# A change to a kernel

A Trainium2 kernel in Tile for eight cores. Each change is traced through the code before it is run; then its result is given, and at the end why.

## The inputs

From the reference program:

~~~python
D_MODEL = 2048
BATCH = 1
SEQ = 512
DEPTH = 1
CHUNK = 64
Q_BLOCK = 128
HEAD_DIM = 128
N_HEADS_DIFF = D_MODEL // 256
DIFF_QK_DIM = HEAD_DIM // 2
N_HEADS_FOX = D_MODEL // 256
WIDTH_DIFF = N_HEADS_DIFF * HEAD_DIM
WIDTH_FOX = N_HEADS_FOX * HEAD_DIM
D_IN_PROJ = 3 * WIDTH_DIFF + 3 * WIDTH_FOX + N_HEADS_FOX
D_FF = 4 * D_MODEL
EPS = 1e-6
OFF_QA = WIDTH_DIFF
OFF_KA = 2 * WIDTH_DIFF
OFF_VA = 3 * WIDTH_DIFF
OFF_QB = 3 * WIDTH_DIFF + WIDTH_FOX
OFF_KB = 3 * WIDTH_DIFF + 2 * WIDTH_FOX
OFF_VB = 3 * WIDTH_DIFF + 3 * WIDTH_FOX
kernel_name = "hybrid_diff_fox_gated_block"
_drawn_inputs = setup_float32
def setup_float32(seed: int = 0) -> dict:
    key = jax.random.key(0)
    ks = jax.random.split(key, 24)
    f32 = jnp.float32
    def dense(k, fan_in, fan_out):
        return jax.random.normal(k, (DEPTH, fan_in, fan_out), f32) * fan_in ** -0.5
    def gain(k, n):
        return 1.0 + 0.05 * jax.random.normal(k, (DEPTH, n), f32)
    def small(k, n, scale=0.01):
        return scale * jax.random.normal(k, (DEPTH, n), f32)
    return {
        "x": jax.random.normal(ks[0], (BATCH, SEQ, D_MODEL), f32),
        "norm_mix": gain(ks[1], D_MODEL),
        "w_in": dense(ks[2], D_MODEL, D_IN_PROJ),
        "b_forget": 2.0 + 0.5 * jax.random.normal(ks[3], (DEPTH, N_HEADS_FOX), f32),
        "qnorm_diff": gain(ks[4], DIFF_QK_DIM),
        "knorm_diff": gain(ks[5], DIFF_QK_DIM),
        "lambda_q1": small(ks[6], DIFF_QK_DIM, 0.1),
        "lambda_k1": small(ks[7], DIFF_QK_DIM, 0.1),
        "lambda_q2": small(ks[8], DIFF_QK_DIM, 0.1),
        "lambda_k2": small(ks[9], DIFF_QK_DIM, 0.1),
        "subln_diff": gain(ks[10], HEAD_DIM),
        "qnorm_fox": gain(ks[11], HEAD_DIM),
        "knorm_fox": gain(ks[12], HEAD_DIM),
        "w_branch_diff": dense(ks[13], WIDTH_DIFF, D_MODEL),
        "w_branch_fox": dense(ks[14], WIDTH_FOX, D_MODEL),
        "w_gate": dense(ks[15], D_MODEL, 2 * D_MODEL),
        "b_gate": small(ks[16], 2 * D_MODEL),
        "w_out": dense(ks[17], D_MODEL, D_MODEL),
        "norm_mlp": gain(ks[18], D_MODEL),
        "w_mlp_up": dense(ks[19], D_MODEL, D_FF),
        "w_mlp_down": dense(ks[20], D_FF, D_MODEL),
    }
def setup_float32(seed=0):
    import zlib
    import numpy as np
    out = dict(_drawn_inputs(seed))
    spreads = {}
    factors = {'qnorm_diff': 3.07,
     'lambda_q1': 132.872,
     'lambda_k2': 166.166,
     'qnorm_fox': 6.37,
     'knorm_fox': 7.322,
     'b_gate': 24.169,
     'lambda_k1': 4.879}
    for name, (base, spread) in spreads.items():
        noise = np.random.default_rng([zlib.crc32(name.encode()), seed]).standard_normal(out[name].shape)
        drawn = base * np.exp(spread * noise) if base else spread * noise
        out[name] = __import__('jax').numpy.asarray(drawn.astype(out[name].dtype))
    for name, factor in factors.items():
        out[name] = (out[name] * factor).astype(out[name].dtype)
    return out
def setup_inputs():
    return {k: jnp.asarray(v).astype(jnp.bfloat16) for k, v in setup_float32(0).items()}
~~~

## The kernel

This version passes the check below. Lines that stand in the diff are not repeated here, as marked.

~~~python
import heapq
from concourse import mybir
import concourse.bass as bass
from concourse.masks import make_identity
ALL = [list(range(8))]
BF = mybir.dt.bfloat16
F32 = mybir.dt.float32
ALU = mybir.AluOpType
AF = mybir.ActivationFunctionType
AX = mybir.AxisListType
EPS = 1e-6
NEG = -1.0e30
SYNC = mybir.DependencyInfo(mybir.DependencyClass.Sync, mybir.DependencyReason.DATA)
def input_shard_spec():
    c = ("core_a", "core_b", "hbm")
    return {
        "x": (None, None, c),
        "norm_mix": (None, c),
        "norm_mlp": (None, c),
        "w_branch_diff": (None, None, c),
        "w_branch_fox": (None, None, c),
        "w_out": (None, None, c),
        "w_mlp_up": (None, None, c),
        "w_mlp_down": (None, c, None),
    }
class Pipe:
    def __init__(self):
# ... lines 28 to 35 stand in the diff
            ready, _, gen = heapq.heappop(self.heap)
            self.now = max(self.now, ready)
            r = next(gen, None)
            if r is not None:
                self.now += r[0]
                self.add(gen, r[1])
    def mm(self, cost, fn):
        self.step(self.now)
        fn()
        self.now += cost
def kernel(tc, ins, outs):
    nc = tc.nc
    ET = mybir.EngineType
    with (
        tc.manual_schedule(engines={ET.PE, ET.DVE, ET.Activation, ET.Pool, ET.SP}),
        tc.sbuf_pool(name="big", bufs=1) as big,
        tc.sbuf_pool(name="cst", bufs=1) as cst,
        tc.sbuf_pool(name="wk", bufs=1) as wk,
        tc.psum_pool(name="ps", bufs=1) as ps,
    ):
        emit(tc, nc, ins, outs[0], big, cst, wk, ps)
def emit(tc, nc, ins, out, big, cst, wk, ps):
    V, A, P, T, S = nc.vector, nc.scalar, nc.gpsimd, nc.tensor, nc.sync
    def after(inst, earlier):
        tc.add_manual_dep(inst.ins, earlier.ins.name, SYNC, reason="load order")
    w_d = big.tile([128, 16, 385], BF, name="w_d", offset=0)
    w_f = big.tile([128, 16, 384], BF, name="w_f", offset=12320)
    wg = [big.tile([128, 16, 256], BF, name=f"wg{i}", offset=24608 + 8192 * i) for i in range(2)]
    hT = big.tile([128, 8, 2, 512], BF, name="hT", offset=40992)
    orv = [[big.tile([128, 8, 256], BF, name=f"orv{b}{h}", offset=57376 + 4096 * (2 * b + h)) for h in range(2)] for b in range(2)]
    mrv = [[big.tile([128, 8, 256], BF, name=f"mrv{h}{m}", offset=73760 + 4096 * (2 * h + m)) for m in range(2)] for h in range(2)]
    wb = big.tile([128, 16, 256], BF, name="wb", offset=90144)
    wo = big.tile([128, 16, 256], BF, name="wo", offset=98336)
    wu = big.tile([128, 16, 1024], BF, name="wu", offset=106528)
    def psa(nm):
        return ps.tile([128, 512], F32, name=nm, tag="a", bufs=4)
    def pstr(nm):
        return ps.tile([128, 1024], BF, name=nm, tag="tr", bufs=2)
    def pspv(nm):
        return ps.tile([128, 512], F32, name=nm, tag="pv", bufs=2)
    def gather(cc, sem, dst, src, pat="R p f -> S p R f"):
        inc = cc.remote_dma_broadcast_einops(dst, src, remote_sem=sem, repeat=pat)
        cc.wait_inc(sem, inc, acquire=[dst])
    xn = cst.tile([128, 4, 256], BF, name="xn")
    small = cst.tile([128, 2], BF, name="small")
    xsrc = ins["x"][0].rearrange("(t p) c -> p t c", p=128)
    A.dma_start(out=xn[:, 0:2, :], in_=xsrc[:, 0:2, :])
    A.dma_start(out=small[:], in_=ins["norm_mix"][0].rearrange("(k p) -> p k", p=128))
    A.dma_start(out=xn[:, 2:4, :], in_=xsrc[:, 2:4, :])
    pid = nc.sync.partition_id()
    pidv = nc.vector.partition_id()
    wgsrc = ins["w_gate"][0].rearrange("(k p) c -> p k c", p=128)
    def load_gate(b, k0, k1):
# ... lines 89 to 94 stand in the diff
    c1 = tc.collective(
        replica_groups=ALL,
        shared_outs=[ssr[:], hT[:]] + [o[:] for b in orv for o in b] + [m[:] for h in mrv for m in h],
        sems=13,
    )
    cc = c1.__enter__()
    sems = list(cc.sems)
    ones = cst.tile([128, 128], F32, name="ones")
    P.memset(ones[:], 1.0)
    onesb = cst.tile([128, 128], BF, name="onesb")
    P.memset(onesb[:], 1.0)
    expo = cst.tile([128, 4], F32, name="expo")
    P.memset(expo[:], -0.5)
    E = cst.tile([128, 512], F32, name="E")
    P.iota(E[:], pattern=[[1, 512]], base=-384, channel_multiplier=-1, allow_small_or_imprecise_dtypes=True)
    g1 = cst.tile([128, 2], F32, name="g1")
    V.tensor_copy(out=g1[:], in_=small[:])
    warm = psa("warm")
    def warmup(n):
        for _ in range(n):
            T.matmul(warm[:, 0:128], lhsT=ident[:], rhs=ident[:], start=True, stop=True)
    warmup(12)
    xT = cst.tile([128, 2, 512], BF, name="xT")
# ... lines 118 to 138 stand in the diff
    warmup(16)
    chain = []
    def load(o, i, depth=3):
        d = S.dma_start(out=o, in_=i)
        if len(chain) >= depth:
# ... lines 144 to 180 stand in the diff
        chain.append(d)
    load(wb[:, 0:8, :], ins["w_branch_diff"][0].rearrange("(k p) c -> p k c", p=128))
    load(wb[:, 8:16, :], ins["w_branch_fox"][0].rearrange("(k p) c -> p k c", p=128))
    wosrc = ins["w_out"][0].rearrange("(k p) c -> p k c", p=128)
    for k0 in (0, 8):
        load(wo[:, k0 : k0 + 8, :], wosrc[:, k0 : k0 + 8, :])
    wusrc = ins["w_mlp_up"][0].rearrange("(k p) c -> p k c", p=128)
    def load_up(k0):
        return load(wu[:, k0 : k0 + 2, :], wusrc[:, k0 : k0 + 2, :], depth=2)
    for k0 in range(0, 10, 2):
        load_up(k0)
    M = cst.tile([128, 128], BF, name="M")
    P.memset(M[:], 0.0)
    P.affine_select(out=M[:], in_=M[:], pattern=[[-1, 128]], compare_op=ALU.is_ge, fill=NEG, base=0, channel_multiplier=1)
    U = cst.tile([128, 128], F32, name="U")
    P.memset(U[:], -1.0)
    P.affine_select(out=U[:], in_=U[:], pattern=[[1, 128]], compare_op=ALU.is_ge, fill=0.0, base=0, channel_multiplier=-1)
    sl8 = cst.tile([128, 8], F32, name="sl8")
    for h in range(8):
        P.memset(sl8[:, h : h + 1], 2.0 ** -(h + 1))
    nsl = cst.tile([128, 1], F32, name="nsl")
    V.tensor_copy(out=nsl[:], in_=sl8[:, bass.ds(pidv, 1)])
    A.activation(out=E[:], in_=E[:], func=AF.Abs, scale=nsl[:])
    V.tensor_scalar(out=E[:], in0=E[:], scalar1=-1.0, scalar2=None, op0=ALU.mult)
    V.memset(E[0:64, 448:512], NEG)
    vx = cst.tile([128, 4], F32, name="vx")
    V.tensor_reduce(out=vx[:], in_=ssr[:].rearrange("p r t -> p t r"), axis=AX.X, op=ALU.add)
    V.tensor_scalar(out=vx[:], in0=vx[:], scalar1=1.0 / 2048, scalar2=EPS, op0=ALU.mult, op1=ALU.add)
    r1 = cst.tile([128, 4], F32, name="r1")
    P.tensor_tensor(out=r1[:], in0=vx[:], in1=expo[:], op=ALU.pow)
    evx = cst.tile([128, 4], F32, name="evx")
    V.tensor_scalar(out=evx[:], in0=vx[:], scalar1=EPS, scalar2=None, op0=ALU.mult)
    rhb = cst.tile([128, 4], BF, name="rhb")
# ... lines 214 to 220 stand in the diff
    gz = [cst.tile([128, 2, 2, 256], F32, name=f"gz{m}") for m in range(2)]
    def gate_evac(b, m, pg):
        V.tensor_tensor(out=gz[m][:, :, b, :], in0=pg[:].rearrange("p (h f) -> p h f", h=2), in1=R1[:].rearrange("p (h f) -> p h f", h=2), op=ALU.mult)
    pg = [psa(f"pgd{m}") for m in range(2)]
    for t in range(4):
        for k0, k1 in ((0, 8), (8, 16)) if t == 0 else ((0, 16),):
            for m in range(2):
                for k in range(k0, k1):
                    T.matmul(pg[m][:, t * 128 : (t + 1) * 128], lhsT=wg[0][:, k, m * 128 : (m + 1) * 128], rhs=hT[:, k // 2, k % 2, t * 128 : (t + 1) * 128], start=(k == 0), stop=(k == 15))
    pR = pspv("pR")
    for j in range(2):
        T.matmul(pR[:], lhsT=onesb[:], rhs=rd[:, j].rearrange("p t f -> p (t f)"), start=(j == 0), stop=(j == 1))
    A.copy(out=R1[:], in_=pR[:])
    for m in range(2):
        gate_evac(0, m, pg[m])
    sf = cst.tile([128, 12], F32, name="sf")
    V.tensor_copy(out=sf[:], in_=sm2[:])
    gq = cst.tile([128, 2], F32, name="gq")
    V.tensor_scalar(out=gq[:, 0:1], in0=sf[:, 0:1], scalar1=sf[:, 1:2], scalar2=64.0**-0.5, op0=ALU.mult, op1=ALU.mult)
    V.tensor_scalar(out=gq[:, 1:2], in0=sf[:, 2:3], scalar1=sf[:, 3:4], scalar2=128.0**-0.5, op0=ALU.mult, op1=ALU.mult)
    gsub = cst.tile([128, 1], F32, name="gsub")
    V.tensor_scalar(out=gsub[:], in0=sf[:, 4:5], scalar1=0.8, scalar2=None, op0=ALU.mult)
    hb = cst.tile([128, 4], F32, name="hb")
    V.tensor_scalar(out=hb[:], in0=sf[:, 8:12], scalar1=0.5, scalar2=None, op0=ALU.mult)
    lsum = cst.tile([128, 2], F32, name="lsum")
    ljunk = wk.tile([128, 64], F32, name="ljunk")
    for j in range(2):
        V.tensor_tensor_reduce(out=ljunk[:], in0=lamv[:, 2 * j, :], in1=lamv[:, 2 * j + 1, :], scale=1.0, scalar=0.0, op0=ALU.mult, op1=ALU.add, accum_out=lsum[:, j : j + 1])
    lexp = cst.tile([128, 2], F32, name="lexp")
    A.activation(out=lexp[:], in_=lsum[:], func=AF.Exp)
    neglam = cst.tile([128, 1], F32, name="neglam")
    V.tensor_scalar(out=neglam[:], in0=lexp[:, 1:2], scalar1=lexp[:, 0:1], scalar2=-0.2, op0=ALU.subtract, op1=ALU.add)
    kT = [cst.tile([128, 512], BF, name=f"kT{b}") for b in range(2)]
    vv = [[cst.tile([128, 128], BF, name=f"v{b}{t}") for t in range(4)] for b in range(2)]
    os_ = [[cst.tile([128, 256], BF, name=f"os{b}{h}") for h in range(2)] for b in range(2)]
# ... lines 256 to 267 stand in the diff
        A.activation(out=ya[:], in_=ya[:], func=AF.Exp, scale=-1.0)
        A.activation(out=ya[:], in_=ya[:], func=AF.Ln, bias=1.0)
        lf = wk.tile([128, 4], F32, name="lf")
        V.scalar_tensor_tensor(out=lf[:], in0=y[:], scalar=0.0, in1=ya[:], op0=ALU.min, op1=ALU.subtract)
        nx = wk.tile([128, 4], F32, name="nx")
# ... lines 273 to 287 stand in the diff
        sq = wk.tile([128, 256], F32, name="sq", bufs=2)
        A.activation(out=sq[:], in_=pq[:, 0:256], func=AF.Square, scale=float(w) ** -0.5)
# ... lines 290 to 334 stand in the diff
        pT = wk.tile([128, 512], BF, name="pT", bufs=2)
        if b == 0:
# ... lines 337 to 360 stand in the diff
        if b == 0:
# ... lines 362 to 368 stand in the diff
                d = load_up(k0)
# ... lines 370 to 375 stand in the diff
                if b == 0 or gf_done[m]:
                    tanh(b, m)
        tanhs_on.append(1)
    def tanh(b, m):
        g = gz[m][:, :, b, :]
        A.activation(out=g, in_=g, func=AF.Tanh, bias=hb[:, 2 * b + m : 2 * b + m + 1], scale=0.5)
    tanhs_on = []
    gf_done = [False, False]
    pipe = Pipe()
    for pair in range(2):
        pq = [psa(f"pqd{2 * pair + i}") for i in range(2)]
        for k in range(16):
            for i in range(2):
# ... lines 389 to 407 stand in the diff
    ms = [[wk.tile([128, 256], BF, name=f"ms{h}{m}") for m in range(2)] for h in range(2)]
    pb = {}
    def branch(h, m, b):
        if b == 0:
            pb[h, m] = psa(f"pb{h}{m}")
        for k in range(8):
            pipe.mm(131, lambda: T.matmul(pb[h, m][:, b * 256 : (b + 1) * 256], lhsT=wb[:, 8 * b + k, m * 128 : (m + 1) * 128], rhs=orv[b][h][:, k, :], start=(k == 0), stop=(k == 7)))
    for h in range(2):
        for m in range(2):
            branch(h, m, 0)
    pipe.step()
    for h in range(2):
        for m in range(2):
            branch(h, m, 1)
            gm = big.tile([128, 512], F32, name=f"gm{h}{m}", offset=32800 + 2048 * m)
            V.scalar_tensor_tensor(out=gm[:], in0=gz[m][:, h, :, :].rearrange("p b f -> p (b f)"), scalar=1.0, in1=pb[h, m][:], op0=ALU.add, op1=ALU.mult)
            V.tensor_tensor(out=ms[h][m][:], in0=gm[:, 0:256], in1=gm[:, 256:512], op=ALU.add)
            gather(cc, sems.pop(0), mrv[h][m][:], ms[h][m][:])
    c1.__exit__(None, None, None)
    xrv = [[big.tile([128, 8, 256], BF, name=f"xrv{h}{m}", offset=40992 + 4096 * (2 * h + m)) for m in range(2)] for h in range(2)]
    ssr2 = cst.tile([128, 8, 4], F32, name="ssr2")
    c2 = tc.collective(replica_groups=ALL, shared_outs=[x[:] for h in xrv for x in h] + [ssr2[:]], sems=5)
    cc = c2.__enter__()
    sems = list(cc.sems)
    x2T = cst.tile([128, 2, 512], BF, name="x2T")
    sq2 = big.tile([128, 2, 512], BF, name="sq2", offset=94240)
    xs = [[wk.tile([128, 256], BF, name=f"xs{h}{m}") for m in range(2)] for h in range(2)]
    for h in range(2):
        pw = [psa(f"pw{h}{m}") for m in range(2)]
        for mk in range(2):
            for m in range(2):
                for k in range(8):
                    T.matmul(pw[m][:, 0:256], lhsT=wo[:, 2 * k + mk, m * 128 : (m + 1) * 128], rhs=mrv[h][mk][:, k, :], start=(mk == 0 and k == 0), stop=(mk == 1 and k == 7))
        for m in range(2):
            po = pw[m]
            x2 = x2T[:, m, h * 256 : (h + 1) * 256]
            V.scalar_tensor_tensor(out=x2, in0=po[:, 0:256], scalar=0.5, in1=xT[:, m, h * 256 : (h + 1) * 256], op0=ALU.mult, op1=ALU.add)
            V.tensor_scalar(out=xs[h][m][:], in0=x2, scalar1=sf[:, 6 + m : 7 + m], scalar2=None, op0=ALU.mult)
            gather(cc, sems.pop(0), xrv[h][m][:], xs[h][m][:])
            A.activation(out=sq2[:, m, h * 256 : (h + 1) * 256], in_=x2, func=AF.Square)
    u = big.tile([128, 8, 512], BF, name="u", offset=32800)
# ... lines 449 to 455 stand in the diff
            pu = psa(f"pu{h}{mp}")
            for j in range(2):
                m = 2 * mp + j
                for mk in range(2):
                    for k in range(8):
                        mm = T.matmul(pu[:, j * 256 : (j + 1) * 256], lhsT=wu[:, 2 * k + mk, m * 128 : (m + 1) * 128], rhs=xrv[h][mk][:, k, :], start=(mk == 0 and k == 0), stop=(mk == 1 and k == 7))
            rl = big.tile([128, 2, 256], F32, name=f"rl{h}{mp}", offset=90144 + 2048 * (mp % 2))
            A.activation(out=rl[:], in_=pu[:].rearrange("p (j f) -> p j f", j=2), func=AF.Relu)
            V.tensor_tensor(out=u[:, 2 * mp : 2 * mp + 2, h * 256 : (h + 1) * 256], in0=rl[:], in1=rl[:], op=ALU.mult)
            if h == 0 and mp == 1:
                for k in range(8):
                    d = load(wdn[k][:], wdsrc[:, k, :])
                    if k == 0:
                        after(d, mm)
                pss = pspv("pss")
                for t in range(4):
                    for m in range(2):
                        T.matmul(pss[:, t : t + 1], lhsT=sq2[:, m, t * 128 : (t + 1) * 128], rhs=onesb[:, 0:1], start=(m == 0), stop=(m == 1))
# ... lines 474 to 492 stand in the diff
        off = 4096 * t + 1024 * q0
        arv.append(big.tile([128, 8, w], BF, name=f"arv{i}", offset=57376 + off))
# ... lines 495 to 528 stand in the diff
            if i > 0:
                finish(i - 1)
        finish(np_ - 1)
~~~

## The check

Each version is built for the chip and then run in the instruction-level simulator with its race detector on. The run must end, and the outputs must be finite and agree with the reference within bounds. A version can fail by a data race, a semaphore race, a deadlock, NaN or inf, wrong values, a read of memory that it has not written, or a refusal by the build. The simulator fills memory that was never written with NaN and refuses most reads of bytes that still belong to an earlier tile. Tile gives a tile its slot at its first write; tiles of one tag take their slots in the order in which the code first writes them, while other ready work may be reordered; a deadlock over slots is found when the kernel is built.

## Change 1, to the kernel above

~~~diff
--- before.py
+++ after.py
@@ -28,8 +28,12 @@
         self.now = 0.0
         self.heap = []
         self.n = 0
-    def add(self, gen, delay):
-        heapq.heappush(self.heap, (self.now + delay, self.n, gen))
+        self.free = {"A": 0.0, "D": 0.0, "P": 0.0}
+    def op(self, e, cost, t):
+        self.free[e] = max(self.free[e], t) + cost
+        return self.free[e] + 130
+    def add(self, gen, ready=None):
+        heapq.heappush(self.heap, (self.now if ready is None else ready, self.n, gen))
         self.n += 1
     def step(self, until=None):
         while self.heap and (until is None or self.heap[0][0] <= until):
@@ -89,6 +93,8 @@
         return S.dma_start(out=wg[b][:, k0:k1, :], in_=wgsrc[:, k0:k1, bass.ds(pid * 256 + 2048 * b, 256)])
     load_gate(0, 0, 4)
     load_gate(0, 4, 8)
+    wfl = ins["w_in"][0].rearrange("(k p) c -> p k c", p=128)
+    S.dma_start(out=w_d[:, :, 384:385], in_=wfl[:, :, bass.ds(pid + 6144, 1)])
     ident = cst.tile([128, 128], BF, name="ident")
     make_identity(nc, ident[:])
     ssr = cst.tile([128, 8, 4], F32, name="ssr")
@@ -118,21 +124,17 @@
     hs = [wk.tile([128, 2, 128], BF, name=f"hs{t}") for t in range(4)]
     ss = cst.tile([128, 4], F32, name="ss")
     junk = wk.tile([128, 256], F32, name="junk")
-    pth = pstr("pth")
+    pth = [ps.tile([128, 1024], BF, name=f"pth{t}", tag="tr" if t < 2 else "pv", bufs=2) for t in range(4)]
+    hops = []
     for t in range(4):
         for k in range(2):
-            T.transpose(pth[:, (2 * t + k) * 128 : (2 * t + k + 1) * 128], xn[:, t, k * 128 : (k + 1) * 128], ident[:])
-    hops = []
+            T.transpose(pth[t][:, k * 128 : (k + 1) * 128], xn[:, t, k * 128 : (k + 1) * 128], ident[:])
+        hops.append(V.tensor_tensor(out=hs[t][:], in0=pth[t][:, 0:256].rearrange("p (k f) -> p k f", k=2), in1=g1[:].unsqueeze(2).to_broadcast([128, 2, 128]), op=ALU.mult))
+        gather(cc, sems.pop(0), hT[:, :, :, t * 128 : (t + 1) * 128], hs[t][:], "R p k f -> S p R k f")
+        sq_last = A.activation(out=junk[:], in_=xn[:, t, :], func=AF.Square, accum_out=ss[:, t : t + 1])
+    gather(cc, sems.pop(0), ssr[:], ss[:])
     for t in range(4):
-        hops.append(V.tensor_scalar(out=hs[t][:, 0, :], in0=pth[:, t * 256 : t * 256 + 128], scalar1=g1[:, 0:1], scalar2=None, op0=ALU.mult))
-        A.activation(out=hs[t][:, 1, :], in_=pth[:, t * 256 + 128 : t * 256 + 256], func=AF.Copy, scale=g1[:, 1:2])
-        gather(cc, sems.pop(0), hT[:, :, :, t * 128 : (t + 1) * 128], hs[t][:], "R p k f -> S p R k f")
-        if t % 2 == 0:
-            V.tensor_tensor_reduce(out=junk[:], in0=xn[:, t, :], in1=xn[:, t, :], scale=1.0, scalar=0.0, op0=ALU.mult, op1=ALU.add, accum_out=ss[:, t : t + 1])
-        else:
-            A.activation(out=junk[:], in_=xn[:, t, :], func=AF.Square, accum_out=ss[:, t : t + 1])
-    gather(cc, sems.pop(0), ssr[:], ss[:])
-    V.tensor_copy(out=xT[:].rearrange("p k (t f) -> p t k f", t=4), in_=pth[:].rearrange("p (t k f) -> p t k f", t=4, k=2))
+        V.tensor_copy(out=xT[:, :, t * 128 : (t + 1) * 128], in_=pth[t][:, 0:256].rearrange("p (k f) -> p k f", k=2))
     for k0 in (8, 12):
         d = load_gate(0, k0, k0 + 4)
         after(d, hops[0])
@@ -144,37 +146,33 @@
             after(d, chain[-depth])
         chain.append(d)
         return d
-    wfl = ins["w_in"][0].rearrange("(k p) c -> p k c", p=128)
     sm2 = cst.tile([128, 12], BF, name="sm2")
     lamv = cst.tile([128, 4, 64], BF, name="lamv")
     def col(name):
         return ins[name][0].rearrange("(p o) -> p o", o=1)
     bgs = ins["b_gate"][0].rearrange("(b k p) -> p b k", p=128, b=2)
+    for j, nm in ((0, "qnorm_diff"), (1, "knorm_diff")):
+        A.dma_start(out=sm2[0:64, j : j + 1], in_=col(nm))
+        A.dma_start(out=sm2[64:128, j : j + 1], in_=col(nm))
+    for j, nm in ((2, "qnorm_fox"), (3, "knorm_fox"), (4, "subln_diff")):
+        A.dma_start(out=sm2[:, j : j + 1], in_=col(nm))
+    for j, nm in enumerate(("lambda_q1", "lambda_k1", "lambda_q2", "lambda_k2")):
+        A.dma_start(out=lamv[:, j, :], in_=ins[nm].broadcast_to([128, 64]))
+    A.dma_start(out=sm2[:, 6:8], in_=ins["norm_mlp"][0].rearrange("(k p) -> p k", p=128))
     little = [(sm2[:, 5:6], lambda: ins["b_forget"][:, bass.ds(pid, 1)].broadcast_to([128, 1]))]
-    for j, nm in ((0, "qnorm_diff"), (1, "knorm_diff")):
-        little.append((sm2[0:64, j : j + 1], lambda nm=nm: col(nm)))
-        little.append((sm2[64:128, j : j + 1], lambda nm=nm: col(nm)))
-    for j, nm in ((2, "qnorm_fox"), (3, "knorm_fox"), (4, "subln_diff")):
-        little.append((sm2[:, j : j + 1], lambda nm=nm: col(nm)))
-    for j, nm in enumerate(("lambda_q1", "lambda_k1", "lambda_q2", "lambda_k2")):
-        little.append((lamv[:, j, :], lambda nm=nm: ins[nm].broadcast_to([128, 64])))
-    little.append((sm2[:, 6:8], lambda: ins["norm_mlp"][0].rearrange("(k p) -> p k", p=128)))
     for b in range(2):
         little.append((sm2[:, 8 + 2 * b : 10 + 2 * b], lambda b=b: bgs[:, b, bass.ds(pid * 2, 2)]))
-    d = load(w_d[:, :, 384:385], wfl[:, :, bass.ds(pid + 6144, 1)])
-    after(d, hops[3])
     for k0 in range(0, 16, 4):
         for s in range(3):
-            load(w_d[:, k0 : k0 + 4, s * 128 : (s + 1) * 128], wfl[:, k0 : k0 + 4, bass.ds(pid * 128 + 1024 * s, 128)], depth=5)
+            d = load(w_d[:, k0 : k0 + 4, s * 128 : (s + 1) * 128], wfl[:, k0 : k0 + 4, bass.ds(pid * 128 + 1024 * s, 128)], depth=5)
+            if len(chain) == 1:
+                after(d, hops[3])
             if k0 > 0 and little:
                 o, i = little.pop(0)
                 S.dma_start(out=o, in_=i())
     for k0 in (0, 8):
         for s in range(3):
             load(w_f[:, k0 : k0 + 8, s * 128 : (s + 1) * 128], wfl[:, k0 : k0 + 8, bass.ds(pid * 128 + 3072 + 1024 * s, 128)])
-            if little:
-                o, i = little.pop(0)
-                S.dma_start(out=o, in_=i())
     for k0 in (0, 8):
         d = load_gate(1, k0, k0 + 8)
         after(d, chain[-3])
@@ -214,7 +212,7 @@
     V.tensor_copy(out=rhb[:], in_=r1[:])
     rlo = cst.tile([128, 4], F32, name="rlo")
     V.tensor_tensor(out=rlo[:], in0=r1[:], in1=rhb[:], op=ALU.subtract)
-    rd = wk.tile([128, 2, 4, 128], BF, name="rd")
+    rd = wk.tile([128, 2, 4, 128], BF, name="rd", tag="rd", bufs=1)
     for j, r in enumerate((rhb, rlo)):
         V.tensor_tensor(out=rd[:, j], in0=ident[:].unsqueeze(1).to_broadcast([128, 4, 128]), in1=r[:].unsqueeze(2).to_broadcast([128, 4, 128]), op=ALU.mult)
     R1 = cst.tile([128, 512], F32, name="R1")
@@ -256,12 +254,13 @@
     cb = cst.tile([128, 512], F32, name="cb")
     osem = {(b, h): sems.pop(0) for b in range(2) for h in range(2)}
     def softmax(lg, bias, n, p, s):
-        nl = wk.tile([128, 512], F32, name="nl", bufs=3)
-        nm = wk.tile([128, 1], F32, name="nm", bufs=3)
+        nl = wk.tile([128, 512], F32, name="nl", bufs=2)
+        nm = wk.tile([128, 1], F32, name="nm", bufs=4)
         V.tensor_tensor_reduce(out=nl[:, 0:n], in0=lg, in1=bias, scale=-1.0, scalar=3.0e38, op0=ALU.add, op1=ALU.min, accum_out=nm[:])
         A.activation(out=p, in_=nl[:, 0:n], func=AF.Exp, bias=nm[:], scale=-1.0, accum_out=s)
     y = cst.tile([128, 4], F32, name="y")
     cb_done = []
+    pv = [1, 1]
     def forget():
         ya = wk.tile([128, 4], F32, name="ya")
         A.activation(out=ya[:], in_=y[:], func=AF.Abs)
@@ -273,15 +272,21 @@
         V.memset(nx[:, 0:1], 0.0)
         for t in range(1, 4):
             V.tensor_tensor(out=nx[:, t : t + 1], in0=nx[:, t - 1 : t], in1=lf[:, t - 1 : t], op=ALU.subtract)
-        ul = wk.tile([128, 512], F32, name="ul")
+        ul = wk.tile([128, 512], F32, name="ul", tag="rd", bufs=1)
         for t in range(4):
             V.tensor_scalar(out=ul[:, t * 128 : (t + 1) * 128], in0=U[:], scalar1=lf[:, t : t + 1], scalar2=nx[:, t : t + 1], op0=ALU.mult, op1=ALU.add)
-        yield 0, 5500
+        x = pipe.op("A", 1600, pipe.op("A", 200, pipe.now))
+        x = pipe.op("D", 1500, x)
+        pipe.free["A"] += 1280
+        yield 0, x + 40
+        while not pv:
+            yield 0, pipe.now + 200
         pc = pspv("pcum")
         T.matmul(pc[:], lhsT=ones[:], rhs=ul[:], start=True, stop=True)
         A.copy(out=cb[:], in_=pc[:])
+        pipe.op("A", 480, pipe.now + 1200)
         cb_done.append(1)
-        yield 1050, 0
+        yield 1050, pipe.now
     def attention(b, t, pq):
         n = (t + 1) * 128
         ns, w = (4, 64) if b == 0 else (2, 128)
@@ -290,45 +295,61 @@
         A.activation(out=vv[b][t][:], in_=pq[:, 256:384], func=AF.Copy, scale=r1[:, t : t + 1])
         if b == 0:
             V.tensor_scalar(out=y[:, t : t + 1], in0=pq[:, 384:385], scalar1=r1[:, t : t + 1], scalar2=sf[:, 5:6], op0=ALU.mult, op1=ALU.add)
-        s4 = wk.tile([128, 4], F32, name="s4", bufs=2)
+        s4 = wk.tile([128, 4], F32, name="s4", bufs=6)
         V.tensor_reduce(out=s4[:, 0:ns], in_=sq[:].rearrange("p (s w) -> p s w", s=ns), axis=AX.X, op=ALU.add)
         V.tensor_scalar(out=s4[:, 0:ns], in0=s4[:, 0:ns], scalar1=evx[:, t : t + 1], scalar2=None, op0=ALU.add)
-        rs = wk.tile([128, 4], F32, name="rs", bufs=2)
+        rs = wk.tile([128, 4], F32, name="rs", bufs=6)
         P.tensor_tensor(out=rs[:, 0:ns], in0=s4[:, 0:ns], in1=expo[:, 0:ns], op=ALU.pow)
-        qk = wk.tile([128, 256], BF, name="qk", bufs=2)
+        x = pipe.op("A", 260, pipe.now + 190)
+        pipe.op("A", 250, x)
+        if b == 0:
+            pipe.op("D", 190, pipe.now + 190)
+        x = pipe.op("D", 130, pipe.op("D", 340, x))
+        yield 0, pipe.op("P", 350 + 160 * ns, x)
+        qk = wk.tile([128, 256], BF, name="qk", bufs=3)
         V.tensor_tensor(out=qk[:].rearrange("p (s w) -> p s w", s=ns), in0=pq[:, 0:256].rearrange("p (s w) -> p s w", s=ns), in1=rs[:, 0:ns].unsqueeze(2).to_broadcast([128, ns, w]), op=ALU.mult)
-        yield 0, 2400
+        yield 0, pipe.op("D", 340, pipe.now) + 40
         pt = pstr(f"ptq{b}{t}")
         for j in range(2):
             T.transpose(pt[:, j * 128 : (j + 1) * 128], qk[:, j * 128 : (j + 1) * 128], ident[:])
         qT = wk.tile([128, 128], BF, name="qT", bufs=3)
         V.tensor_scalar(out=qT[:], in0=pt[:, 0:128], scalar1=gq[:, b : b + 1], scalar2=None, op0=ALU.mult)
         A.copy(out=kT[b][:, t * 128 : (t + 1) * 128], in_=pt[:, 128:256])
-        yield 130, 800
+        x = pipe.now + 330
+        yield 130, max(pipe.op("D", 190, x), pipe.op("A", 160, x)) + 40
         while b == 1 and not cb_done:
-            yield 0, 300
-        s = wk.tile([128, 2], F32, name="s", bufs=2)
-        rc = wk.tile([128, 2], F32, name="rc", bufs=3)
+            yield 0, pipe.now + 300
+        s = wk.tile([128, 2], F32, name="s", bufs=6)
+        rc = wk.tile([128, 2], F32, name="rc", bufs=6)
         if b == 0:
             p = wk.tile([128, 2, 512], BF, name="p", bufs=2)
             for i in range(2):
                 lg = psa(f"lg{t}{i}")
                 T.matmul(lg[:, 0:n], lhsT=qT[64 * i : 64 * i + 64, :], rhs=kT[0][64 * i : 64 * i + 64, 0:n], start=True, stop=True)
                 softmax(lg[:, 0:n], E[:, 384 - 128 * t : 512], n, p[:, i, 0:n], s[:, i : i + 1])
+            x = pipe.now
+            for i in range(2):
+                x = max(x, pipe.now + (i + 1) * n / 1.95) + 190
+                x = pipe.op("D", 90 + 1.04 * n, x)
+                x2 = pipe.op("A", 280 + 0.83 * n, x)
+                x = pipe.now
+            yield 2 * n / 1.95, x2
             V.reciprocal(out=rc[:], in_=s[:])
-            c = wk.tile([128, 1], F32, name="c", bufs=2)
+            c = wk.tile([128, 1], F32, name="c", bufs=6)
             V.tensor_scalar(out=c[:], in0=rc[:, 1:2], scalar1=s[:, 0:1], scalar2=neglam[:], op0=ALU.mult, op1=ALU.mult)
             pc = wk.tile([128, 512], BF, name="pc", bufs=2)
             V.scalar_tensor_tensor(out=pc[:, 0:n], in0=p[:, 1, 0:n], scalar=c[:], in1=p[:, 0, 0:n], op0=ALU.mult, op1=ALU.add)
-            yield n / 1.95, 1400 + 3.2 * n
+            yield 0, pipe.op("D", 530 + 1.04 * n, pipe.now) + 40
         else:
             pc = wk.tile([128, 512], BF, name="pf", bufs=2)
             lg = psa(f"lf{t}")
             T.matmul(lg[:, 0:n], lhsT=qT[:], rhs=kT[1][:, 0:n], start=True, stop=False)
             T.matmul(lg[:, n - 128 : n], lhsT=ident[:], rhs=M[:], start=False, stop=True)
             softmax(lg[:, 0:n], cb[:, 0:n], n, pc[:, 0:n], s[:, 0:1])
+            x = pipe.op("A", 280 + 0.83 * n, pipe.op("D", 90 + 1.04 * n, pipe.now + n / 1.95 + 260))
+            yield n / 1.95 + 66, x + 40
             V.reciprocal(out=rc[:, 0:1], in_=s[:, 0:1])
-            yield n / 1.95 + 66, 900 + 2.0 * n
+            pipe.op("D", 80, pipe.now)
         pt = pstr(f"ptp{b}{t}")
         for j in range(t + 1):
             T.transpose(pt[:, j * 128 : (j + 1) * 128], pc[:, j * 128 : (j + 1) * 128], ident[:])
@@ -337,24 +358,30 @@
             A.copy(out=pT[:, 0:n], in_=pt[:, 0:n])
         else:
             V.tensor_copy(out=pT[:, 0:n], in_=pt[:, 0:n])
-        yield n / 1.95, 450 + 1.0 * n
+        x = pipe.now + n / 1.95 + 190
+        yield n / 1.95, pipe.op("A", 60 + 0.83 * n, x) + 40 if b == 0 else pipe.op("D", 70 + 0.55 * n, x) + 40
+        while not pv:
+            yield 0, pipe.now + 200
+        pv.pop()
         po = pspv(f"po{b}{t}")
         for j in range(t + 1):
             T.matmul(po[:, 0:128], lhsT=pT[:, j * 128 : (j + 1) * 128], rhs=vv[b][j][:], start=(j == 0), stop=(j == t))
-        on = wk.tile([128, 128], BF, name="on", bufs=2)
+        on = wk.tile([128, 128], BF, name="on", bufs=3)
         if b == 0:
             o2 = wk.tile([128, 128], F32, name="o2", bufs=2)
-            so = wk.tile([128, 1], F32, name="so", bufs=2)
+            so = wk.tile([128, 1], F32, name="so", bufs=6)
             A.activation(out=o2[:], in_=po[:, 0:128], func=AF.Square, scale=rc[:, 0:1], accum_out=so[:])
             V.tensor_scalar(out=so[:], in0=so[:], scalar1=1.0 / 128, scalar2=EPS, op0=ALU.mult, op1=ALU.add)
-            ro = wk.tile([128, 1], F32, name="ro", bufs=2)
+            ro = wk.tile([128, 1], F32, name="ro", bufs=6)
             P.tensor_tensor(out=ro[:], in0=so[:], in1=expo[:, 0:1], op=ALU.pow)
-            yield n / 1.95, 1500
+            x = pipe.op("A", 340, pipe.now + n / 1.95 + 190)
+            yield n / 1.95, pipe.op("P", 510, pipe.op("D", 70, x))
             V.tensor_scalar(out=on[:], in0=po[:, 0:128], scalar1=ro[:], scalar2=rc[:, 0:1], op0=ALU.mult, op1=ALU.mult)
-            yield 0, 450
+            yield 0, pipe.op("D", 320, pipe.now) + 40
         else:
             V.tensor_scalar(out=on[:], in0=po[:, 0:128], scalar1=rc[:, 0:1], scalar2=None, op0=ALU.mult)
-            yield n / 1.95, 600
+            yield n / 1.95, pipe.op("D", 260, pipe.now + n / 1.95 + 190) + 40
+        pv.append(1)
         pt = pstr(f"pto{b}{t}")
         T.transpose(pt[:, 0:128], on[:], ident[:])
         dst = os_[b][t // 2][:, (t % 2) * 128 : (t % 2) * 128 + 128]
@@ -362,7 +389,9 @@
             V.tensor_scalar(out=dst, in0=pt[:, 0:128], scalar1=gsub[:], scalar2=None, op0=ALU.mult)
         else:
             last_o = V.tensor_copy(out=dst, in_=pt[:, 0:128])
+        x = pipe.op("D", 190, pipe.now + 260)
         if t % 2 == 1:
+            pipe.op("P", 50, x)
             gather(cc, osem[b, t // 2], orv[b][t // 2][:], os_[b][t // 2][:])
         if b == 1 and t == 3:
             for k0 in range(10, 16, 2):
@@ -370,6 +399,7 @@
                 if k0 == 10:
                     after(d, last_o)
             tanhs()
+        yield 66, pipe.now
     def tanhs():
         for m in range(2):
             for b in range(2):
@@ -389,19 +419,20 @@
                 t = 2 * pair + i
                 pipe.mm(198, lambda: T.matmul(pq[i][:, 0:385], lhsT=hT[:, k // 2, k % 2, t * 128 : (t + 1) * 128], rhs=w_d[:, k, :], start=(k == 0), stop=(k == 15)))
         for i in range(2):
-            pipe.add(attention(0, 2 * pair + i, pq[i]), 100 + 1200 * i)
+            pipe.add(attention(0, 2 * pair + i, pq[i]))
         if pair == 1:
-            pipe.add(forget(), 1400)
+            pipe.add(forget(), pipe.now + 600)
     for t in range(4):
         pq = psa(f"pqf{t}")
         for k in range(16):
             pipe.mm(197, lambda: T.matmul(pq[:, 0:384], lhsT=hT[:, k // 2, k % 2, t * 128 : (t + 1) * 128], rhs=w_f[:, k, :], start=(k == 0), stop=(k == 15)))
-        pipe.add(attention(1, t, pq), 100)
+        pipe.add(attention(1, t, pq))
     for m in range(2):
         pgf = psa(f"pgf{m}")
         for k in range(16):
             pipe.mm(263, lambda: T.matmul(pgf[:], lhsT=wg[1][:, k, m * 128 : (m + 1) * 128], rhs=hT[:, k // 2, k % 2, :], start=(k == 0), stop=(k == 15)))
         gate_evac(1, m, pgf)
+        pipe.op("D", 600, pipe.now + 190)
         gf_done[m] = True
         if tanhs_on:
             tanh(1, m)
@@ -449,7 +480,10 @@
     wdn = [big.tile([128, 2048], BF, name=f"wdn{k}", offset=4096 * k if k < 6 else 24608 + 4096 * (k - 6)) for k in range(8)]
     wdsrc = ins["w_mlp_down"][0].rearrange("(k p) c -> p k c", p=128)
     ss2 = cst.tile([128, 4], F32, name="ss2")
-    x2n = cst.tile([128, 4, 256], BF, name="x2n")
+    xsel = [wk.tile([128, 2, 2048], BF, name="xsel0"), big.tile([128, 2, 2048], BF, name="xsel1", offset=98336)]
+    for x in xsel:
+        P.memset(x[:], 0.0)
+    v2 = cst.tile([128, 4], F32, name="v2")
     r2 = cst.tile([128, 4], F32, name="r2")
     for h in range(2):
         for mp in range(4):
@@ -474,19 +508,18 @@
                 V.tensor_copy(out=ss2[:], in_=pss[:, 0:4])
                 gather(cc, sems.pop(0), ssr2[:], ss2[:])
                 c2.__exit__(None, None, None)
-            if h == 1 and mp < 2:
-                for t in (2 * mp, 2 * mp + 1):
+            if h == 1 and mp == 1:
+                V.tensor_reduce(out=v2[:], in_=ssr2[:].rearrange("p r t -> p t r"), axis=AX.X, op=ALU.add)
+                V.tensor_scalar(out=v2[:], in0=v2[:], scalar1=1.0 / 2048, scalar2=EPS, op0=ALU.mult, op1=ALU.add)
+                V.reciprocal(out=r2[:], in_=v2[:])
+            if h == 1 and mp in (1, 2):
+                for t in (2 * mp - 2, 2 * mp - 1):
                     pt = pstr(f"ptn{t}")
                     for m in range(2):
                         T.transpose(pt[:, m * 128 : (m + 1) * 128], x2T[:, m, t * 128 : (t + 1) * 128], ident[:])
-                    V.tensor_copy(out=x2n[:, t, :], in_=pt[:, 0:256])
-            if h == 1 and mp == 2:
-                V.tensor_reduce(out=r2[:], in_=ssr2[:].rearrange("p r t -> p t r"), axis=AX.X, op=ALU.add)
-                V.tensor_scalar(out=r2[:], in0=r2[:], scalar1=1.0 / 2048, scalar2=EPS, op0=ALU.mult, op1=ALU.add)
-                V.reciprocal(out=r2[:], in_=r2[:])
-    pieces = [(0, 0, 4), (1, 0, 4), (2, 0, 4), (3, 0, 2), (3, 2, 3), (3, 3, 4)]
+                    V.tensor_scalar(out=xsel[t // 2][:, t % 2, bass.ds(pidv * 256, 256)], in0=pt[:, 0:256], scalar1=v2[:, t : t + 1], scalar2=None, op0=ALU.mult)
+    pieces = [(t, q, q + 2) for t in range(3) for q in (0, 2)] + [(3, 0, 2), (3, 2, 3), (3, 3, 4)]
     np_ = len(pieces)
-    base = {}
     arv, frv = [], []
     for i, (t, q0, q1) in enumerate(pieces):
         w = 64 * (q1 - q0)
@@ -495,34 +528,29 @@
         frv.append(big.tile([128, 8, w], BF, name=f"frv{i}", offset=73760 + off))
     with tc.collective(replica_groups=ALL, shared_outs=[a[:] for a in arv] + [f[:] for f in frv], sems=2 * np_) as cc:
         sems = list(cc.sems)
-        parts = {}
         def finish(i):
             t, q0, q1 = pieces[i]
             w = 64 * (q1 - q0)
             fs = wk.tile([128, w], BF, name=f"fs{i}")
             if t < 3:
-                pr = wk.tile([128, 256], F32, name="acc")
+                pr = wk.tile([128, 128], F32, name="acc", bufs=2)
                 V.tensor_reduce(out=pr[:], in_=arv[i][:].rearrange("p r f -> p f r"), axis=AX.X, op=ALU.add)
             else:
                 pr = pspv(f"pr{i}")
                 for r in range(8):
                     T.matmul(pr[:, 0:w], lhsT=ident[:], rhs=arv[i][:, r, :], start=(r == 0), stop=(r == 7))
-            V.scalar_tensor_tensor(out=fs[:], in0=pr[:, 0:w], scalar=r2[:, t : t + 1], in1=x2n[:, t, 64 * q0 : 64 * q1], op0=ALU.mult, op1=ALU.add)
+            V.tensor_scalar(out=fs[:], in0=pr[:, 0:w], scalar1=r2[:, t : t + 1], scalar2=None, op0=ALU.mult)
             gather(cc, sems.pop(0), frv[i][:], fs[:])
-            S.dma_start(out=out[0, t * 128 : (t + 1) * 128, :].rearrange("p (r f) -> p r f", r=8)[:, :, 64 * q0 : 64 * q1], in_=frv[i][:])
+            S.dma_start(out=out[0, t * 128 : (t + 1) * 128, 512 * q0 : 512 * q1].rearrange("p (r f) -> p r f", r=8), in_=frv[i][:])
         for i, (t, q0, q1) in enumerate(pieces):
             w = 64 * (q1 - q0)
-            part = big.tile([128, 8, w], BF, name=f"part{i}", offset=90144 + (4096 * (i % 2) if t < 3 else 4096 + 1024 * q0))
+            part = big.tile([128, 8, w], BF, name=f"part{i}", offset=90144 + 4096 * (t % 2) + 1024 * q0)
+            flat = part[:].rearrange("p r f -> p (r f)")
             for q in range(q0, q1):
                 pd = psa(f"pd{t}{q}")
                 for k in range(8):
-                    T.matmul(pd[:].rearrange("p (r f) -> p r f", r=8), lhsT=u[:, k, t * 128 : (t + 1) * 128], rhs=wdn[k][:].rearrange("p (r q f) -> p r q f", r=8, q=4)[:, :, q, :], start=(k == 0), stop=(k == 7))
-                dst = part[:, :, 64 * (q - q0) : 64 * (q - q0) + 64]
-                src = pd[:].rearrange("p (r f) -> p r f", r=8)
-                if q % 2 == 0:
-                    V.tensor_copy(out=dst, in_=src)
-                else:
-                    A.copy(out=dst, in_=src)
+                    T.matmul(pd[:], lhsT=u[:, k, t * 128 : (t + 1) * 128], rhs=wdn[k][:, q * 512 : (q + 1) * 512], start=(k == 0), stop=(k == 7))
+                V.tensor_tensor(out=flat[:, 512 * (q - q0) : 512 * (q - q0) + 512], in0=pd[:], in1=xsel[t // 2][:, t % 2, q * 512 : (q + 1) * 512], op=ALU.add)
             sem = sems.pop(0)
             inc = cc.remote_dma_broadcast_einops(arv[i][:], part[:], remote_sem=sem, rearrange="R p S f -> S p R f")
             cc.wait_inc(sem, inc, acquire=[arv[i][:]])
~~~

### Trace

1. Hunks in order.
- `Pipe`: adds `free` and `op`; `add` takes an absolute `ready`.
- SP: `w_d[:, :, 384:385]` is loaded early, and `wfl` moves up.
- Front: `pth` becomes four tiles (tags "tr" and "pv"), `hs` is written by one `tensor_tensor`, the squares go to ACT, and `xT` is copied per t.
- Loads: most small loads move to the ACT queue, `little` keeps three entries, and `after(d, hops[3])` sits on the first `w_d` load.
- `rd` and `ul` share tag "rd", bufs 1.
- Attention and `forget`: new yields, a `pv` token list, and changed bufs.
- MLP: `xsel` and `v2` replace `x2n`; the transposes move.
- Tail: nine pieces, contiguous columns, and the residual is added in `part`.

2. Pipe. `step` does `self.now += r[0]; self.add(gen, r[1])`, and every changed yield now gives an absolute time. The last `yield 66, pipe.now` re-enters once, and `next(gen, None)` then ends it. The conditional in `yield n / 1.95, pipe.op(...) + 40 if b == 0 else ...` binds to the second element only. The polling loops add 200 or 300, so time advances and no Python loop spins.

3. Early load. `w_d` sits at offset 0 with no earlier owner. `wfl` and `pid` are both defined before use, and the old `wfl` line is gone. The twelve other `w_d` loads cover columns 0 to 383.

4. Front PSUM. Tags a 4, tr 2 and pv 2 make eight banks. `pth0` and `pth1` take the tr slots, `pth2` and `pth3` the pv slots, each 2 KiB. Are they freed? Their last reads are the `xT` copies, emitted before `pR` and any `pstr`. The `tensor_tensor` has one PSUM input (`pth`) and one SBUF input (`g1`), which meets the PSUM page of the Trainium skill: at most one tensor input from PSUM. `xT[:, k, t*128+f]` gets the same element as the old rearranged copy. Semaphore pops are 4+1+4+4=13, matching `sems=13`.

5. Small loads. `sm2` columns: 0 and 1 in two halves each, 2, 3, 4, 5, 6:8, 8:10, 10:12, so all twelve are written. `lamv` has four rows. `little` holds three entries and nine iterations have `k0 > 0`, so none is left over. `chain` has length 1 at the first `w_d` load, because the early load bypasses `load`. Tile orders the reads in `sf` and `lsum` behind both queues.

6. "rd" tag. `rd` is 2*4*128*2=2048 bytes and `ul` 512*4=2048. `rd` is last read by the `pR` matmuls, emitted long before `forget`, so the single slot frees.

7. Emission order by the model's clock, with zero at the end of pair 1, the engines taken as idle there and the PE time of the yields left out. Attention 2: A to 450, D to 1310, P to 2430. Attention 3, on the same idle start: P to 3420. `forget` starts at 600, after both wrote `y`, so all four columns exist. Its D reservation ends near 5030, and it wakes near 5200. `qk` of attention 2 is emitted near 2430 and of attention 3 near 3420. `pqf1` is first written at 3152, when pq3, `pqf0` and `pqf1` hold three of four "a" slots. At `pqf2` (6304) `pqf0` and `pqf1` are still held, at `pqf3` (9456) only `pqf2`. At `pgf0` (12608) `pqf2` and `pqf3` are held. Each `lg` is consumed by a `softmax` emitted directly after its matmul, so one spare slot suffices.

8. Does a later t overtake an earlier one, so that `kT[b][:, 0:n]` or a half of `os_` is sent unwritten? Within a pair the second attention queues behind the first on A, D and P and has the larger n. Fox attentions start at least 3152 apart, and `cb_done` is set before the first reaches its loop. The order holds in the first pair, in pair 1 and in the fox run.

9. The new yield between `p` and `pc` holds `p` longer. Only two `p` tiles are live: attentions 0 and 1 emit `pc` before attention 2 writes its first `p`, after 6336 plus several microseconds. `nl` with bufs 2 is read by the Exp emitted right after each write.

10. Tokens and slots. A `po` is popped before its first write and returned after `on`, so at most two are open. `forget` takes `pcum` only with a token present, and its `A.copy` follows at once. Could a `pT` copy on V block while V still owes the `on` that frees a `po`? That takes two holders of `po`, two waiting `pT` and a fifth attention at the copy. By the clock, attentions 2 and 3 both emit their `on` before the third fox attention reaches its copy. No such pile-up appears.

11. Space, in bytes rounded to 32 per tile. `big` ends at 106528+32768=139296. `cst` is about 29952 after `x2n` leaves and `v2` enters. `wk`: named tiles 41216, scratch for `forget` and small rotating tiles about 1568, so about 42784. The total is about 212032, against 224 KiB minus 16 KiB, about 208 KiB, the sizes the SBUF page of the Trainium skill gives. It fits by about 800 bytes.

12. `xsel`. `xsel1` occupies 98336 to 106528, exactly the bytes of `wo`, whose last reads are the `pw` matmuls emitted earlier; those need only earlier gathers, so the Pool memset cannot be part of a cycle. The memset covers both tiles, and V then overwrites `bass.ds(pidv * 256, 256)`, at most 1792+256=2048. Same tile, so Tile orders Pool before V. `v2` is produced at mp 1, before the scaling in the same pass, and `ssr2` is acquired through `gather`.

13. Values. Old: `pr * r2 + x2`. New: each core adds `x2 * v2` in its own 256 columns and zeros elsewhere; the sum over cores times `r2 = 1/v2` gives the same. Rounding is bf16 relative to values of matching scale.

14. Layout. For (t,0,2), w=128: flat column 512*(q-q0)+j is output column 512*q+j; core S receives S*128..S*128+127 of 1024, and `out[..., 512*q0:512*q1]` as "(r f)" restores it. For (3,3,4), w=64, likewise. `part` offsets: t=0 gives 90144 and 92192, t=1 gives 94240 and 96288, t=3 ends at 98336, below `xsel1`. t=2 reuses t=0's bytes through Tile's release, and t=3 reuses t=1's. `arv` and `frv` stay in their 16 KiB ranges. Semaphores are 18 for 18 pops. `acc` [128, 128] matches w=128 for t<3.

15. Weighing: no fault was followed to a failure. The riskiest new access is the V write at a `pidv` offset into `xsel1` over old `wo` bytes; the `P.memset(x[:], 0.0)` on that tile and the earlier `pw` matmuls close it. The remaining doubts are the narrow space margin and the slot order of the reshaped pipeline. The forecast is a pass.

Verdict before the run: it passes the check (chance of passing: 80 in 100).

### Result

The version passed the check.

## Why change 1 passed

A near version deadlocked:

~~~text
concourse.bass_interp.DeadlockException: Deadlock detected!
Tile rd_306 (needed by I-307, InstTensorTensor from kernel.py::217) is waiting for a slot of tag 'offset=90144 bytes=2048 bufs=1 align_bytes=32' of pool 'big' (bufs=1); live tiles on the bytes of that tag's free slots: wb_121.
If tiles on the same bytes must be live at the same time, give one of them other bytes, for example with offset= or a larger ring window.
Core 0, ins I-308, InstTensorTensor from kernel.py::217 deadlocked waiting for instruction I-307, InstTensorTensor from kernel.py::217 to start in instruction I-308
[cut]
~~~

From that version to this one (the hunks that bear on the fault; 8 others are left out):

~~~diff
--- before.py
+++ after.py
@@ -213,5 +213,5 @@
     rlo = cst.tile([128, 4], F32, name="rlo")
     V.tensor_tensor(out=rlo[:], in0=r1[:], in1=rhb[:], op=ALU.subtract)
-    rd = big.tile([128, 2, 4, 128], BF, name="rd", offset=90144)
+    rd = wk.tile([128, 2, 4, 128], BF, name="rd", tag="rd", bufs=1)
     for j, r in enumerate((rhb, rlo)):
         V.tensor_tensor(out=rd[:, j], in0=ident[:].unsqueeze(1).to_broadcast([128, 4, 128]), in1=r[:].unsqueeze(2).to_broadcast([128, 4, 128]), op=ALU.mult)
@@ -272,5 +273,5 @@
         for t in range(1, 4):
             V.tensor_tensor(out=nx[:, t : t + 1], in0=nx[:, t - 1 : t], in1=lf[:, t - 1 : t], op=ALU.subtract)
-        ul = wk.tile([128, 512], F32, name="ul")
+        ul = wk.tile([128, 512], F32, name="ul", tag="rd", bufs=1)
         for t in range(4):
             V.tensor_scalar(out=ul[:, t * 128 : (t + 1) * 128], in0=U[:], scalar1=lf[:, t : t + 1], scalar2=nx[:, t : t + 1], op0=ALU.mult, op1=ALU.add)
~~~

The near version broke on slot ownership. It put `rd` at `big.tile([128, 2, 4, 128], BF, name="rd", offset=90144)`, the very bytes where `wb` begins (`offset=90144`). The message says that `rd_306` waits for that 2048-byte slot while `wb_121` is live on it.

The rule is stated with the check: a tile takes its slot at its first write, and here it waits for the tile on those bytes to be released. `wb` is first written by the loads emitted before `rd`, and is released only after the `branch` matmuls. Those matmuls write four `pb` tiles, which need all four slots of tag "a". `pgd0` and `pgd1` hold two of these slots until `gate_evac` multiplies them by `R1`, which is built from `rd`. So `rd` waits for `wb`, and `wb`'s release waits, through those slots, for `rd`.

In this version `rd = wk.tile([128, 2, 4, 128], BF, name="rd", tag="rd", bufs=1)` has bytes outside `big`. Its only sharer, `ul`, is written after `rd`'s reads by the `pR` matmuls, so that single slot frees. The 8 other hunks between the versions are not printed, and no run shows whether any of them is needed; the message names only `rd` and `wb`.

On a chip. No chip run of this version is shown, and a pass in the simulator leaves that open.

The trace in hindsight. Step 6 decided it: `rd` and `ul` share one 2048-byte slot, and the `pR` matmuls are emitted before `forget`. Recounted, 2*4*128*2 and 512*4 both give 2048.

Step 12's "exactly the bytes of `wo`" holds: 98336+8192=106528. Step 4's thirteen pops and step 14's eighteen hold.

Step 7's timeline and step 10's "No such pile-up appears" rest on the model's clock, an estimate; the pass settles that doubt for the build. Step 7's "A to 450" is a slip without effect: with the engines taken as idle at zero, it counts only the first A reservation, and the second, 250 from 580, ends at 830. Step 11's 29952 for `cst` and 42784 for `wk` recount from the printed tiles, and the pass settles that the space fits.

To carry over. When a tile is placed at a fixed offset or on a shared tag, check that the previous owner's last read does not depend on the new tile's own result.
